# A change to a kernel

A Trainium2 kernel in raw Bass. Each change is traced through the code before it is run; then its result is given, and at the end why.

## The inputs

From the reference program:

~~~python
D_MODEL = 1024
BATCH = 1
SEQ = 512
DEPTH = 2
DEC_BATCH = 8
DEC_SEQ = 16
PAST_LEN = 256
CHUNK = 64
N_A_LAYERS = DEPTH // 2
N_B_LAYERS = DEPTH - N_A_LAYERS
MLSTM_INNER = 2 * D_MODEL
MLSTM_HEADS = 4
MLSTM_HEAD_DIM = MLSTM_INNER // MLSTM_HEADS
QKV_BLOCK = 4
CONV_WIDTH = 4
MLA_HEADS = 8
QK_NOPE_DIM = 128
QK_ROPE_DIM = 64
V_HEAD_DIM = 128
KV_LORA_RANK = 256
Q_LORA_RANK = 384
MLA_GATE_WIDTH = MLA_HEADS * V_HEAD_DIM
MLA_SCALE = 1.0 / math.sqrt(QK_NOPE_DIM + QK_ROPE_DIM)
ROPE_BASE = 10000.0
Q_BLOCK = 128
EPS = 1e-6
kernel_name = "yoco_mlstm_mla_stream_step"
~~~

The reference program's inputs, by name, type and shape:

~~~text
x_prompt: float32 [1, 512, 1024]
x_sample: float32 [8, 16, 1024]
state_mlstm_C: float32 [1, 8, 4, 512, 512]
state_mlstm_n: float32 [1, 8, 4, 512]
state_mlstm_m: float32 [1, 8, 4]
state_mlstm_conv: float32 [1, 8, 3, 2048]
cache_mla_ckv: float32 [8, 256, 256]
cache_mla_kpe: float32 [8, 256, 64]
a_norm_w: float32 [1, 1024]
a_w_in: float32 [1, 1024, 4096]
a_conv_w: float32 [1, 4, 2048]
a_conv_b: float32 [1, 2048]
a_w_q: float32 [1, 512, 4, 4]
a_w_k: float32 [1, 512, 4, 4]
a_w_v: float32 [1, 512, 4, 4]
a_w_gates: float32 [1, 6144, 8]
a_b_gates: float32 [1, 8]
a_outnorm_w: float32 [1, 2048]
a_skip: float32 [1, 2048]
a_w_out: float32 [1, 2048, 1024]
kv_norm_w: float32 [1024]
kv_w_dkv: float32 [1024, 320]
kv_latent_norm_w: float32 [256]
kv_w_uk: float32 [256, 8, 128]
kv_w_uv: float32 [256, 8, 128]
b_norm_w: float32 [1, 1024]
b_w_in: float32 [1, 1024, 1408]
b_q_norm_w: float32 [1, 384]
b_w_uq: float32 [1, 384, 1536]
b_w_out: float32 [1, 1024, 1024]
final_norm_w: float32 [1024]
~~~

## The kernel

This version passes the check below. Parts that the changes do not touch are left out, as marked.

~~~python
import math
from contextlib import ExitStack
import concourse.bass as bass
from concourse import mybir
F32 = mybir.dt.float32
BF16 = mybir.dt.bfloat16
ACT = mybir.ActivationFunctionType
ALU = mybir.AluOpType
AX_X = mybir.AxisListType.X
P = 128
SEQ, STREAMS, STEP, PAST = 512, 8, 16, 256
T = SEQ + STREAMS * STEP
TT = T // P
NP = SEQ // P
HALF = T // 2
# ... lines 16 to 21 left out
TAPS = 4
HIST = TAPS - 1
PROMPT_X = HIST + SEQ
XPW = PROMPT_X + STREAMS * (HIST + STEP)
G8 = 2 * HEADS
VG = P + G8
LAT, ROPE, QLORA = 256, 64, 384
RT, QT = LAT // P, QLORA // P
AH = 8
PAIRS = AH // 2
EPS = 1e-6
# ... lines 33 to 38 stand in the diff
V_CONV = 0
V_CB = V_CONV + NI * TAPS
V_ON = V_CB + NI
V_SK = V_ON + NI
# ... lines 43 to 47 left out
V_QN = V_LN + RT
V_N = V_QN + QT
# ... lines 50 to 74 left out
    def up(self, sem, step=1):
        self.tally(sem, step).k += 1
        return step
    def skip(self, sem, n=1, step=1):
        self.tally(sem, step).k += n
    def all(self, sem, ahead=0, step=1):
        t = self.tally(sem, step)
        v = t.value(ahead)
        return v if t.j is not None or v > 0 else None
    def next(self, sem, step=1):
        v = self.all(sem, 1, step)
        self.skip(sem, 1, step)
        return v
# ... lines 88 to 101 left out
def program(nc, i, o):
    with ExitStack() as ctx:
# ... lines 104 to 111 left out
        bank = [pb(f"bank_{n}", 512) for n in range(4)]
# ... lines 113 to 123 left out
        ident = sb("ident", [P, P])
        ones_f = sb("ones_f", [P, P])
# ... lines 126 to 148 left out
        def take(*dims):
            return shaped(cut(math.prod(dims)), dims)
        def take16(*dims):
            return shaped(cut(math.prod(dims) // 2).bitcast(BF16), dims)
        class Buffers:
            def __init__(self, stage, fill, free, bfill, bfree):
                def raised(what, which):
                    return {n: sem(f"{stage}_{what}_{n}") for n in which}
                self.fill, self.free = raised("work_filled", fill), raised("work_emptied", free)
                self.bfill, self.bfree = raised("bank_filled", bfill), raised("bank_emptied", bfree)
        A = Buffers("A", (0, 1), (0, 1), (0, 2), (0, 2))
# ... lines 160 to 163 left out
        E = Buffers("E", (0, 1), (0, 1), range(4), range(4))
# ... lines 165 to 270 left out
        lf, b_row, a_row, a2, wu_row, em_row, t_row = (take(T) for _ in range(7))
# ... lines 272 to 277 left out
        ckv = take(RT, T)
        kpe = take(T)
        cq = take(QT, T)
        rope_c, rope_s = take(T), take(T)
        swap = take(P)
        uv = take(RT, AH * P)
        pe_raw = take(T)
        rot = take(T)
# ... lines 286 to 295 stand in the diff
        osT = take(RT, AH, STREAMS, STEP)
        q0 = top[0]
        csq = take(QT, T)
        top[0] = q0
# ... lines 300 to 306 stand in the diff
        uq = pairw[:, 0:9].rearrange("p (a b) c -> p a b c", a=3)
        uk = pairw[:, 9:13].rearrange("p (a b) c -> p a b c", a=2)
        ukt = pairw[:, 13:17].rearrange("p (a b) c -> p a b c", a=2)
        qn = [take(T) for _ in range(2)]
        kn = [take(SEQ) for _ in range(2)]
# ... lines 312 to 314 left out
        pexp = [take(SEQ) for _ in range(2)]
# ... lines 316 to 318 left out
        out_sq = [take(SEQ) for _ in range(2)]
        sample_sq = take(KD, P)
        warm = take(1)
        area[0] = xb.rearrange("p a b -> p (a b)")
        top[0] = 0
# ... lines 324 to 330 stand in the diff
        def scratch_written(eng):
            for written in (v_out, k_out, z_out):
                for s in range(2):
                    eng.wait_ge(written[s], 16 * (NI // 2))
# ... lines 335 to 359 left out
        def _(sp):
# ... lines 361 to 372 left out
            for dst, name in [(wv_c, "wv"), (wk_c[:], "wk"), (bdmask[:], "bdmask")]:
                sp.dma_start(dst, i[name]).then_inc(base_in, c.up(base_in, 16))
            for dst, name in [(hist, "hist"), (wq_c[:], "wq"), (gqkv, "gqkv"), (ident[:], "ident")]:
                sp.dma_start(dst, i[name]).then_inc(const_in, c.up(const_in, 16))
            first_weights(2)
            first_weights(3)
            for dst, name in ((rowc[0:HEADS], "rows"), (n_t, "n0"), (bmask, "bmask"), (parity, "parity"), (later, "later"), (wq_rep, "wq_rep")):
                sp.dma_start(dst, i[name]).then_inc(misc_in, c.up(misc_in, 16))
# ... lines 381 to 402 left out
            def load_kv(h):
                op = sp.dma_start(vh.rearrange("p a b c -> p a (b c)"), chunks(v_dram, h, slice(0, SEQ)))
                op.then_inc(hv_in, 16)
                sp.dma_start(v_s[h % 2], chunks(v_dram, h, slice(SEQ, T))).then_inc(hv_in, 16)
# ... lines 407 to 413 left out
            def stage_b(h):
                for n in range(STEPS):
# ... lines 416 to 428 left out
                    if n == 1:
                        if h:
                            sp.wait_ge(y_ready, 2 * h)
                        sp.dma_start(zh, chunks(z_dram, h, slice(0, T))).then_inc(hz_in, 16)
# ... lines 433 to 442 left out
            for dst, src in ((o["s_n"], n_t), (o["p_n"], p_n), (o["m"], m_out[0:HEADS])):
                sp.dma_start(dst, src).then_inc(out_done, c.up(out_done, 16))
            for s in range(CS):
                sp.wait_ge(c_out[s], 16 * HEADS * STEPS // CS)
            for s in range(2):
# ... lines 448 to 454 stand in the diff
                for s in range(SLOTS):
                    load_weight((m + 1) * SLOTS + 2 * NI + s, s, C.fill[s // 2] if s % 2 == 0 else None)
            c.rounds(KD // 2, stage_c)
# ... lines 458 to 461 left out
            sp.dma_start(qz, i["query_masks"]).then_inc(misc_in, c.up(misc_in, 16))
            sp.dma_start(pairw, i["pairw"][0]).then_inc(pair_in, c.up(pair_in, 16))
# ... lines 464 to 467 left out
            sp.dma_start(o["ckv"], ckv).then_inc(out_done, c.up(out_done, 16))
            sp.wait_ge(kpe_ready, c.next(kpe_ready))
            sp.dma_start(o["kpe"], kpe[0:ROPE]).then_inc(out_done, c.up(out_done, 16))
            load_weight(at + 6, 2, Dd.fill[0])
            load_weight(at + 7, 3, Dd.fill[1])
            for p in range(PAIRS - 1):
                sp.wait_ge(pair_done, c.next(pair_done))
                sp.dma_start(pairw, i["pairw"][p + 1]).then_inc(pair_in, c.up(pair_in, 16))
                for r in range(2):
                    load_weight(at + 8 + 2 * p + r, (2 * p + r) % SLOTS, gate_mm)
            def load_keys(b):
# ... lines 479 to 481 left out
                sp.dma_start(keys[s], i["keys"][b]).then_inc(keys_in[s], c.up(keys_in[s], 16))
# ... lines 483 to 485 left out
            sp.wait_ge(E.bfill[1], PAIRS * NP)
# ... lines 487 to 501 left out
        def _(pe):
# ... lines 503 to 515 left out
            def sum_squares(bufs, w, sq_tiles, n):
                pe.wait_ge(bufs.free[w], c.all(bufs.free[w]))
                for k in range(n):
                    pe.wait_ge(squares, c.next(squares))
# ... lines 520 to 529 left out
            pe.wait_ge(squares_summed, c.next(squares_summed))
# ... lines 531 to 534 left out
            def stage_a(j, end=False):
                def to_tokens(n, s_of, q, src):
                    if (due := c.all(A.bfree[2 * q])) is not None:
                        pe.wait_ge(A.bfree[2 * q], due)
# ... lines 539 to 547 left out
                    last.then_inc(A.bfill[2 * q], c.up(A.bfill[2 * q]))
# ... lines 549 to 830 left out
            pe.wait_ge(squares_summed, c.next(squares_summed))
            c.skip(squares, KD)
            for a in range(2):
                last = mm(bank[a][:, 0:HALF], ones_f[:], gate[:, 0, a * HALF:(a + 1) * HALF], start=True, stop=True)
            last.then_inc(G.bfill[2], c.up(G.bfill[2]))
            pe.wait_ge(C.free[1], c.all(C.free[1]))
            c.skip(root, 2)
            def weights(slot):
# ... lines 839 to 849 stand in the diff
            pe.wait_ge(normed, c.all(normed, ahead=KD))
            project(Dd, 1, weights(3), xb, KD)
            mean_square(lsq, RT)
            project(Dd, 0, weights(0), xb, KD)
            for a in range(2):
                last = mm(bank[2 + a][:, 0:HALF], swap, pe_raw[:, a * HALF:(a + 1) * HALF], start=True, stop=True)
# ... lines 856 to 859 left out
            mean_square(csq, QT)
# ... lines 861 to 863 left out
            for r in range(RT):
                last = nc.tensor.transpose(bank[0][:, r * P:(r + 1) * P], ckv[:, r, SEQ:T], ident[:])
            last.then_inc(Dd.bfill[0], c.up(Dd.bfill[0]))
# ... lines 867 to 870 left out
            def sample_scores(b):
                s = b % 2
                own = keys[b % 3]
                pe.wait_ge(keys_in[b % 3], c.next(keys_in[b % 3], step=16))
                pe.wait_ge(qb_ready, c.next(qb_ready))
                pe.wait_ge(E.bfree[s], c.all(E.bfree[s]))
# ... lines 877 to 887 stand in the diff
            out_order = iter([(t, k) for t in range(2) for k in range(KD - 2)]
                             + [(t, k) for t in range(2) for k in (KD - 2, KD - 1)]
                             + [(t, k) for t in range(2, KD) for k in range(KD)])
            def out_calls(n):
                for _ in range(n):
# ... lines 893 to 912 left out
            def stage_e(p):
# ... lines 914 to 927 left out
                tokens(work[1], swap, pe_raw, True, True).then_inc(E.fill[1], c.up(E.fill[1]))
# ... lines 929 to 943 left out
                def scores(u):
# ... lines 945 to 952 left out
                    if (due := c.all(E.bfree[b])) is not None:
                        pe.wait_ge(E.bfree[b], due)
                    mm(bank[b][:, 0:n], qn[a][:, t * P:(t + 1) * P], kn[a][:, 0:n], start=True, stop=False)
                    op = mm(bank[b][:, 0:n], qz[:, a, t * P:(t + 1) * P], kz_pe[:, a, 0:n], start=False, stop=True)
                    op.then_inc(E.bfill[b], c.up(E.bfill[b]))
                    c.skip(E.bfree[b])
                def turn(u):
                    t, b = u % NP, 2 + u % 2
                    pe.wait_ge(prob_ready, c.next(prob_ready))
                    if (due := c.all(E.bfree[b])) is not None:
                        pe.wait_ge(E.bfree[b], due)
                    for s in range(t + 1):
                        last = nc.tensor.transpose(bank[b][:, s * P:(s + 1) * P], pexp[u % 2][:, s * P:(s + 1) * P], ident[:])
                    last.then_inc(E.bfill[b], c.up(E.bfill[b]))
                    c.skip(E.bfree[b])
                def outputs(a):
                    pe.wait_ge(E.bfree[2], c.all(E.bfree[2]))
                    pe.wait_ge(E.bfree[3], c.all(E.bfree[3]))
# ... lines 971 to 976 left out
                def gate_tiles(k_all):
                    for at in k_all:
# ... lines 979 to 987 left out
                        if k == KD - 1:
                            last.then_inc(gate_mm, c.up(gate_mm))
# ... lines 990 to 1004 left out
                if p == PAIRS - 1:
# ... lines 1006 to 1009 left out
            for p in range(PAIRS):
                stage_e(p)
            def sample_turn(b):
# ... lines 1013 to 1020 stand in the diff
                s = b % 2
                pe.wait_ge(E.bfree[2 + s], c.all(E.bfree[2 + s]))
                if (due := c.all(F.free[s])) is not None:
# ... lines 1024 to 1026 left out
                for r in range(RT):
                    for q in range(3):
                        lhs = keys[b % 3][:, 6 + 2 * q + r, :] if q < 2 else kv_tok[:, r * P:(r + 1) * P]
# ... lines 1030 to 1043 left out
            for s in range(2):
                pe.wait_ge(F.free[s], c.all(F.free[s]))
                pe.wait_ge(E.bfree[s], c.all(E.bfree[s]))
            for h in range(AH):
# ... lines 1048 to 1051 left out
                if h % 4 == 3:
                    last.then_inc(E.bfill[h // 4], c.up(E.bfill[h // 4]))
            for g in range(2):
                pe.wait_ge(E.bfree[2 + g], c.all(E.bfree[2 + g]))
            for t in range(KD):
                g, at = t // 4, (t % 4) * P
                for k in range(KD):
                    if t == 0 and k % 4 == 0:
                        pe.wait_ge(E.bfree[k // 4], c.all(E.bfree[k // 4], ahead=1))
                    last = mm(bank[2 + g][:, at:at + P], out_weight(t, k), og[:, k, SEQ:T], start=k == 0, stop=k == KD - 1)
                if t % 4 == 3:
                    last.then_inc(H.bfill[2 + g], c.up(H.bfill[2 + g]))
# ... lines 1064 to 1074 left out
        def _(act):
# ... lines 1076 to 1079 left out
            for k in range(KD):
                act.wait_ge(x_in[k // 2], c.all(x_in[k // 2], ahead=1, step=16))
                nc.scalar.activation(sq[:, k, :], x_a[:, k, :], ACT.Square).then_inc(squares, c.up(squares))
# ... lines 1083 to 1089 left out
            def stage_a(j):
                for s in range(2):
# ... lines 1092 to 1106 left out
                    if (due := c.all(A.bfill[2], ahead=-1)) is not None:
                        act.wait_ge(A.bfill[2], due)
# ... lines 1109 to 1119 left out
            act.wait_ge(misc_in, c.next(misc_in, step=16))
            act.wait_ge(misc_in, c.all(misc_in, ahead=5, step=16))
# ... lines 1122 to 1130 left out
            nc.scalar.activation(t_row[R], t_row[R], ACT.Ln, bias=ones_f[R, 0:1]).then_inc(softplus, c.up(softplus))
# ... lines 1132 to 1164 left out
            act.wait_ge(G.bfree[0], c.all(G.bfree[0], ahead=1))
            act.wait_ge(cols_ready, 4)
            def weights(h):
# ... lines 1168 to 1172 left out
                for t in range(NP - 1):
                    a_s = cols[:, 0, t, h:h + 1]
                    raised = exp_ready if t == NP - 2 else act_own
# ... lines 1176 to 1194 left out
            def turned(h, t):
# ... lines 1196 to 1198 left out
                for q in range(KH):
                    raised = turn_out if q == KH - 1 else act_own
# ... lines 1201 to 1203 left out
                    op.then_inc(raised, c.up(raised))
# ... lines 1205 to 1236 left out
            def stage_c(m):
                for s in range(2):
                    act.wait_ge(C.free[s], c.next(C.free[s]))
                    op = nc.scalar.activation(gate[:, m * 2 + s, :], x1[:, m * 2 + s, :], ACT.Square)
                    op.then_inc(squares, c.up(squares))
            c.rounds(KD // 2, stage_c)
            def latent(n):
# ... lines 1244 to 1246 left out
                if n < RT:
                    nc.scalar.activation(lsq[:, n, :], ckv[:, n, :], ACT.Square).then_inc(squares, c.up(squares))
            def query(n):
# ... lines 1250 to 1254 left out
                nc.scalar.activation(csq[:, n, :], cq[:, n, :], ACT.Square).then_inc(squares, c.up(squares))
# ... lines 1256 to 1277 left out
            act.wait_ge(Dd.bfill[0], c.next(Dd.bfill[0]))
            nc.scalar.activation(kv_tok, bank[0][:, 0:LAT], ACT.Copy).then_inc(tok_ready, c.up(tok_ready))
            def exponentials(bufs, b, out, n):
                act.wait_ge(max_ready, c.next(max_ready))
                op = nc.scalar.activation(out, bank[b][:, 0:n], ACT.Exp, bias=nmx[:, b:b + 1], scale=ASCALE,
                                          accum_out=rsum[:, b:b + 1])
                op.then_inc(bufs.bfree[b], c.up(bufs.bfree[b]))
            def stage_e(p):
                for w, dst in ((0, qn[0]), (1, qn[1]), (0, pe_raw)):
                    act.wait_ge(E.fill[w], c.next(E.fill[w]))
                    nc.scalar.activation(two(dst), halves(work[w]), ACT.Copy).then_inc(E.free[w], c.up(E.free[w]))
# ... lines 1289 to 1293 left out
                def keep_gate(r):
                    if p == PAIRS - 1:
                        return
                    act.wait_ge(gate_mm, c.next(gate_mm))
# ... lines 1298 to 1303 left out
                def turned(u):
                    t, b = u % NP, 2 + u % 2
                    act.wait_ge(E.bfill[b], c.next(E.bfill[b]))
                    op = nc.scalar.activation(ptm[:, 0:t + 1, t * P:(t + 1) * P],
                                              bank[b][:, 0:(t + 1) * P].rearrange("p (a b) -> p a b", b=P), ACT.Copy)
                    op.then_inc(E.bfree[b], c.up(E.bfree[b]))
# ... lines 1310 to 1321 left out
            def sample_queries(b):
                if b == 0:
                    act.wait_ge(E.free[1], 4 * PAIRS)
                op = nc.scalar.activation(qb[b % 2], qs[:, :, b].rearrange("p a h t -> p a (h t)"), ACT.Copy)
                op.then_inc(qb_ready, c.up(qb_ready))
            def sample_turned(b):
# ... lines 1328 to 1330 left out
                act.wait_ge(E.bfill[2 + s], c.next(E.bfill[2 + s]))
                op = nc.scalar.activation(pts[s].rearrange("p a b -> p (a b)"), bank[2 + s][:, 0:3 * P], ACT.Copy)
                op.then_inc(E.bfree[2 + s], c.up(E.bfree[2 + s]))
                c.skip(F.fill[s])
            def square_out(t):
                act.wait_ge(O.free[t % 2], c.next(O.free[t % 2]))
                if t > 2:
                    act.wait_ge(out_summed, t - 2)
                dst = out_sq[t % 2] if t else out_sum
# ... lines 1340 to 1349 stand in the diff
                    nc.scalar.activation(warm, eps_t[:], ACT.Sqrt).then_inc(act_own, c.up(act_own))
                sample_turned(b)
                for t in out_after.get(b, ()):
# ... lines 1353 to 1358 left out
            for g in range(2):
                act.wait_ge(H.bfree[2 + g], c.next(H.bfree[2 + g]))
                tiles = slice(4 * g, 4 * g + 4)
                op = nc.scalar.activation(sample_sq[:, tiles, :], x1[:, tiles, SEQ:T], ACT.Square)
# ... lines 1363 to 1367 left out
        def _(dve):
            c = Counts(dve)
            v = nc.vector
            def invert(out):
                dve.wait_ge(root, c.next(root))
                v.reciprocal(out, out).then_inc(dve_own, c.up(dve_own))
# ... lines 1374 to 1381 left out
            def add_square(k):
                dve.wait_ge(squares, c.next(squares))
                raised = squares_summed if k == KD - 1 else dve_own
                op = v.tensor_tensor(sq[:, 0, :], sq[:, 0, :], sq[:, k, :], ALU.add)
                op.then_inc(raised, c.up(raised))
# ... lines 1387 to 1416 left out
            def stage_a(j):
                for s in range(2):
                    n = j * 2 + s
                    if (due := c.all(A.bfill[0], ahead=-1)) is not None:
                        dve.wait_ge(A.bfill[0], due)
# ... lines 1422 to 1434 left out
                    for tap in range(1, TAPS):
# ... lines 1436 to 1439 left out
                        raised = conv_done if tap == TAPS - 1 else dve_own
                        op = v.scalar_tensor_tensor(a1, x_streams(s, tap), w, a1, ALU.mult, ALU.add)
                        op.then_inc(raised, c.up(raised))
# ... lines 1443 to 1450 left out
                    for q, (slot, ready, out) in enumerate(((vs, vs_ready, v_out), (ks, ks_ready, k_out))):
                        dve.wait_ge(A.bfill[2 * q], c.next(A.bfill[2 * q]))
# ... lines 1453 to 1457 left out
                        for m, (t, b) in enumerate(parts):
                            raised = ready if m else dve_own
                            v.tensor_copy(slot[s][:, t, :], b[:, :, 0:P]).then_inc(raised, c.up(raised))
                        dve.wait_ge(dve_own, c.all(dve_own))
                        if (due := c.all(A.bfree[0])) is not None:
                            dve.wait_ge(A.bfree[0], due)
                        if (due := c.all(A.bfree[2])) is not None:
                            dve.wait_ge(A.bfree[2], due)
                        for m, (t, b) in enumerate(parts):
                            raised = A.bfree[2 * q] if m else dve_own
                            op = v.tensor_tensor(gacc[:, t, :], gacc[:, t, :], b[:, :, P:VG], ALU.add)
                            op.then_inc(raised, c.up(raised))
# ... lines 1470 to 1476 left out
            dve.wait_ge(misc_in, c.next(misc_in, step=16))
            dve.wait_ge(misc_in, c.all(misc_in, ahead=5, step=16))
# ... lines 1479 to 1484 left out
            def keep_k(h):
                for j in range(KQ):
                    if vector_keeps(h, j):
                        q, a = divmod(j, 2)
                        dve.wait_ge(proj_mm, key_place(h, j))
                        v.tensor_copy(k_t[:, q, a * HALF:(a + 1) * HALF], keys_at(h, j)).then_inc(k_kept, 1)
# ... lines 1491 to 1496 left out
            v.tensor_tensor_scan(b_row[R], keep, lf[R], 0.0, ALU.mult, ALU.add).then_inc(dve_own, c.up(dve_own))
# ... lines 1498 to 1505 left out
            v.tensor_tensor_scan(m_row[R], reset, a2[R], FAR, ALU.add, ALU.max).then_inc(dve_own, c.up(dve_own))
# ... lines 1507 to 1564 left out
            def stream_queries(h):
                dve.wait_ge(q_out, (KH + 1) * (h + 1))
                dve.wait_ge(dve_own, c.all(dve_own))
                for par in range(2):
                    raised = qm_ready if par else dve_own
                    op = v.tensor_tensor(qm[:, :, par, :], q_t,
                                         wpar[:, par, :].unsqueeze(1).to_broadcast([P, KH, P]), ALU.mult)
                    op.then_inc(raised, c.up(raised))
            def weight_args(h):
                if h:
                    dve.wait_ge(pv_mm, TT * h - 1)
                for t in range(TT):
                    raised = dmax_ready if t == TT - 1 else dve_own
                    op = v.scalar_tensor_tensor(pt[:, OFF[t]:OFF[t] + P], mbw[:, t * P:(t + 1) * P],
                                                cols[:, 0, t, h:h + 1], later[:, t // NP, :], ALU.max, ALU.add)
                    op.then_inc(raised, c.up(raised))
# ... lines 1581 to 1591 left out
            def statistics(h, t):
# ... lines 1593 to 1596 left out
                if t == NP:
# ... lines 1598 to 1601 left out
                    v.tensor_tensor(nq[:, 1:2], nq[:, 0:1], den, ALU.add).then_inc(dve_own, c.up(dve_own))
# ... lines 1603 to 1609 left out
                v.reciprocal(own[:, 2:3], own[:, 1:2]).then_inc(dve_own, c.up(dve_own))
# ... lines 1611 to 1634 left out
            def add_skip(h, part, tile):
                dve.wait_ge(turn_out, TT * h + tile + 1)
                for q in range(KH):
                    n = h * KH + q
                    raised = y_added if q == KH - 1 else dve_own
                    v.scalar_tensor_tensor(h_t[:, q, part], xc[:, n, part], vec[:, V_SK + n:V_SK + n + 1],
                                           h_t[:, q, part], ALU.mult, ALU.add).then_inc(raised, c.up(raised))
# ... lines 1642 to 1684 left out
            def stage_c(m):
                for s in range(2):
# ... lines 1687 to 1689 left out
                    v.tensor_tensor(x, x, halves(work[s]), ALU.add).then_inc(C.free[s], c.up(C.free[s]))
# ... lines 1691 to 1695 left out
            for n, dst in enumerate((ckv[:, 0, :], ckv[:, 1, :], pe_raw)):
                w = n % 2
                dve.wait_ge(Dd.fill[w], c.next(Dd.fill[w]))
                op = v.tensor_tensor(two(dst), halves(work[w]), two(rstd[:]), ALU.mult)
                op.then_inc(Dd.free[w], c.up(Dd.free[w]))
                for k in range(4 * n, min(4 * n + 4, KD)):
                    scale_norm(xb, x1, V_BN, rstd[:], k, normed)
# ... lines 1703 to 1709 stand in the diff
                dve.wait_ge(dve_own, c.all(dve_own))
                dve.wait_ge(free, c.all(free))
                for m, (rows, out) in enumerate(outs):
                    raised = done if m == len(outs) - 1 else dve_own
                    v.tensor_tensor(out[rows], pe_raw[rows], rot[rows], ALU.add).then_inc(raised, c.up(raised))
            dve.wait_ge(rope_mm, c.next(rope_mm))
            for a in range(2):
                part = slice(a * HALF, (a + 1) * HALF)
                op = v.tensor_tensor(rot[:, part], bank[2 + a][:, 0:HALF], rope_s[:, part], ALU.mult)
                op.then_inc(dve_own, c.up(dve_own))
            v.tensor_tensor(pe_raw, pe_raw, rope_c, ALU.mult).then_inc(dve_own, c.up(dve_own))
            dve.wait_ge(dve_own, c.all(dve_own))
            v.tensor_tensor(kpe, pe_raw, rot, ALU.add).then_inc(kpe_ready, c.up(kpe_ready))
            invert(qrstd)
            for k in range(QT):
                scale_norm(cq, cq, V_QN, qrstd, k, cq_ready if k == QT - 1 else dve_own)
            def row_max(bufs, b, n):
                dve.wait_ge(bufs.bfill[b], c.next(bufs.bfill[b]))
                v.reduce_max(mx[:, b:b + 1], bank[b][:, 0:n], AX_X).then_inc(dve_own, c.up(dve_own))
                dve.wait_ge(dve_own, c.all(dve_own))
                op = v.tensor_scalar(nmx[:, b:b + 1], mx[:, b:b + 1], -ASCALE, None, ALU.mult)
                op.then_inc(max_ready, c.up(max_ready))
            def probabilities(bufs, b, rows):
                dve.wait_ge(bufs.bfree[b], c.next(bufs.bfree[b]))
# ... lines 1734 to 1739 stand in the diff
                for a in range(2):
                    w = 1 - a
                    if a:
# ... lines 1743 to 1746 left out
                v.tensor_tensor(pe_raw, pe_raw, rope_c, ALU.mult).then_inc(dve_own, c.up(dve_own))
                v.tensor_tensor(two(rot), halves(work[1]), two(rope_s), ALU.mult).then_inc(E.free[1], c.up(E.free[1]))
                dve.wait_ge(dve_own, c.all(dve_own))
                dve.wait_ge(E.free[1], c.all(E.free[1]))
                for a, rows in enumerate((slice(0, ROPE), slice(ROPE, P))):
                    raised = qz_ready if a else dve_own
                    v.tensor_tensor(qz[rows, a, :], pe_raw[rows], rot[rows], ALU.add).then_inc(raised, c.up(raised))
# ... lines 1754 to 1759 left out
                for n in range(4):
                    a, r = divmod(n, RT)
                    raised = (pair_done, dve_own, dve_own, E.free[1])[n]
                    op = v.tensor_copy(qs[:, r, :, p * 2 + a, :], own_tiles(work[1][:, n * P:(n + 1) * P]))
                    op.then_inc(raised, c.up(raised))
# ... lines 1765 to 1773 left out
                for u in range(2 * NP):
                    row_max(E, u % 2, (u % NP + 1) * P)
                    if u == 0:
                        c.skip(E.fill[0])
                    else:
                        probabilities(E, (u - 1) % 2, pexp[(u - 1) % 2][:, 0:((u - 1) % NP + 1) * P])
                    if u == NP + 1:
# ... lines 1781 to 1787 stand in the diff
            def add_out(t):
                w = t % 2
                dve.wait_ge(O.fill[w], c.next(O.fill[w]))
                x = x1[:, t, 0:SEQ]
                op = v.tensor_tensor(x, x, work[1][:, w * SEQ:(w + 1) * SEQ], ALU.add)
                op.then_inc(O.free[w], c.up(O.free[w]))
            def keep_sample(b):
                s = b % 2
                dve.wait_ge(F.fill[s], c.next(F.fill[s]))
# ... lines 1797 to 1806 stand in the diff
            add_out(KD - 2)
            keep_sample(STREAMS - 1)
            add_out(KD - 1)
            for g in range(2):
                dve.wait_ge(E.bfill[g], c.next(E.bfill[g]))
                tiles = slice(4 * g, 4 * g + 4)
                op = v.tensor_tensor(og[:, tiles, SEQ:T], bank[g][:, :].rearrange("p (a b) -> p a b", b=P),
                                                 gate[:, tiles, SEQ:T], ALU.mult)
                op.then_inc(E.bfree[g], c.up(E.bfree[g]))
            def add_sample(g):
                dve.wait_ge(H.bfill[2 + g], c.next(H.bfill[2 + g]))
                x = x1[:, 4 * g:4 * g + 4, SEQ:T]
                op = v.tensor_tensor(x, x, bank[2 + g][:, :].rearrange("p (a b) -> p a b", b=P), ALU.add)
                op.then_inc(H.bfree[2 + g], c.up(H.bfree[2 + g]))
# ... lines 1821 to 1826 left out
            v.reciprocal(rstd[:, prompt], rstd[:, prompt]).then_inc(dve_own, c.up(dve_own))
# ... lines 1828 to 1835 left out
            v.reciprocal(rstd[:, sample], rstd[:, sample]).then_inc(dve_own, c.up(dve_own))
# ... lines 1837 to 1840 left out
        def _(pool):
            c = Counts(pool)
            g = nc.gpsimd
            g.memset(eps_t[:], EPS).then_inc(pool_own, c.up(pool_own))
            g.memset(ones_f[:], 1.0).then_inc(ones_ready, c.up(ones_ready))
            pool.wait_ge(base_in, c.all(base_in, ahead=3, step=16))
            g.tensor_scalar(wk_s[:], wk_c[:], KSCALE, None, ALU.mult).then_inc(pool_own, c.up(pool_own))
            pool.wait_ge(pool_own, c.all(pool_own))
            for n in range(NI):
                for q, w in enumerate((wv_c, wk_s[:, 0:NI])):
                    op = g.tensor_tensor(basis[:, q, n, 0:P].rearrange("p (a b) -> p a b", b=4), bdmask[:],
                                         w[:, n].unsqueeze(1).to_broadcast([P, 32, 4]), ALU.mult)
                    raised = basis_ready if q else pool_own
                    op.then_inc(raised, c.up(raised))
            pool.wait_ge(misc_in, 16 * 6)
            pool.wait_ge(pool_own, c.all(pool_own))
            g.tensor_tensor(wqk, wq_rep, wk_s[:, 0:NI].unsqueeze(2).to_broadcast([P, NI, 4, 4]),
                            ALU.mult).then_inc(pool_own, c.up(pool_own))
            pool.wait_ge(pool_own, c.all(pool_own))
            g.tensor_tensor(wqk[:, :, :, 0:2], wqk[:, :, :, 0:2], wqk[:, :, :, 2:4],
                            ALU.add).then_inc(pool_own, c.up(pool_own))
            pool.wait_ge(pool_own, c.all(pool_own))
            pool.wait_ge(basis_ready, NI)
            g.tensor_tensor(wk_s[:, 0:NI], wqk[:, :, :, 0], wqk[:, :, :, 1], ALU.add).then_inc(pool_own, c.up(pool_own))
            pool.wait_ge(pool_own, c.all(pool_own))
            def stage_a(j):
                for s in range(2):
                    n = j * 2 + s
                    pool.wait_ge(tap0, c.next(tap0))
                    g.tensor_copy(tails[:, n, 0, :], xin[s][:, SEQ:PROMPT_X]).then_inc(pool_own, c.up(pool_own))
# ... lines 1871 to 1876 left out
            def head_basis(h):
                if h:
                    pool.wait_ge(proj_mm, PROJ * h)
                for n, (out, w) in enumerate(((bdk, wk_s), (bdq, wq_c))):
                    for q in range(KH):
                        raised = bd_ready if n == 1 and q == KH - 1 else pool_own
                        op = g.tensor_tensor(out[:, q, :].rearrange("p (a b) -> p a b", b=4), bdmask[:],
                                             w[:, h * KH + q, :].unsqueeze(1).to_broadcast([P, 32, 4]), ALU.mult)
                        op.then_inc(raised, c.up(raised))
            def inverse_root(h, t):
                own = tiny[:, t]
                pool.wait_ge(var_ready, TT * h + t + 1)
                g.tensor_tensor(own[:, 4:5], own[:, 3:4], half_neg, ALU.pow).then_inc(pool_own, c.up(pool_own))
                pool.wait_ge(pool_own, c.all(pool_own))
                g.tensor_tensor(own[:, 5:6], own[:, 4:5], own[:, 2:3], ALU.mult).then_inc(pool_own, c.up(pool_own))
                pool.wait_ge(pool_own, c.all(pool_own))
                op = g.tensor_scalar(own[:, 6:7], mv[:, t, 0:1], own[:, 5:6], -1.0, ALU.mult, ALU.mult)
                op.then_inc(pow_ready, 1)
            def add_k(h, t):
# ... lines 1896 to 1898 left out
                else:
                    pool.wait_ge(pool_own, c.all(pool_own))
                    first = kwsum
                raised = kwsum_ready if t == NP - 1 else pool_own
                g.tensor_tensor(kwsum, first, kh[:, :, t, :], ALU.add).then_inc(raised, c.up(raised))
            def gated(h, part, n):
                pool.wait_ge(hz_in, 16 * (h + 1))
                pool.wait_ge(y_added, 2 * h + n)
                tiles = slice(h * KH, (h + 1) * KH)
# ... lines 1908 to 1911 left out
            for h in range(HEADS):
# ... lines 1913 to 1923 left out
                gated(h, slice(0, SEQ), 1)
                inverse_root(h, NP)
            gated(HEADS - 1, slice(SEQ, T), 2)
            c.skip(squares, KD)
            pool.wait_ge(squares, c.next(squares))
            c.skip(squares_summed)
            for k in range(1, KD):
                pool.wait_ge(squares, c.next(squares))
                raised = squares_summed if k == KD - 1 else pool_own
# ... lines 1933 to 1942 stand in the diff
                g.tensor_copy(kz_pe[rows, a], kpe[rows, 0:SEQ]).then_inc(raised, c.up(raised))
            pool.wait_ge(out_squared, c.next(out_squared))
            for t in range(1, KD):
                pool.wait_ge(out_squared, c.next(out_squared))
                op = g.tensor_tensor(out_sum, out_sum, out_sq[t % 2], ALU.add)
                op.then_inc(out_summed, c.up(out_summed))
                pool.wait_ge(out_summed, c.all(out_summed))
def _tiles(a, k):
    return a.reshape(k, P, -1).transpose(1, 0, 2)
def _lay_out(np, x):
    f = np.float32
    at = lambda name: np.asarray(x[name])
    tokens = np.concatenate([at("x_prompt").reshape(SEQ, D), at("x_sample").reshape(STREAMS * STEP, D)])
    col = lambda a: np.asarray(a).reshape(-1, P).T
# ... lines 1957 to 1984 left out
    stream_of = token // STEP
    after = token[:, None] > token[None, :]
# ... lines 1987 to 1998 left out
    cos = np.tile(np.cos(ang), (4, 1)).astype(f)
    sin = np.tile(np.concatenate([-np.sin(ang), np.sin(ang)]), (2, 1)).astype(f)
    swap = np.zeros((P, P), f)
    swap[(token // ROPE) * ROPE + (token + half) % ROPE, token] = 1.0
    uq = at("b_w_uq")[0].reshape(QT, P, PAIRS, 2, P + ROPE)
    nope = uq[..., :P].transpose(2, 1, 3, 0, 4)
    rope = uq[..., P:].transpose(2, 1, 0, 3, 4).reshape(PAIRS, P, 1, QT, P)
    uk = at("kv_w_uk")
    uk_a = uk.reshape(RT, P, PAIRS, 2, P).transpose(2, 1, 3, 0, 4)
    uk_t = uk.transpose(2, 1, 0).reshape(P, PAIRS, 2, RT, P).transpose(1, 0, 2, 3, 4)
    pairw = np.concatenate([np.concatenate([nope, rope], axis=2).reshape(PAIRS, P, 9, P),
                            uk_a.reshape(PAIRS, P, 4, P), uk_t.reshape(PAIRS, P, 4, P)], axis=2)
    ckv_c, kpe_c = at("cache_mla_ckv"), at("cache_mla_kpe")
    keys_t = ckv_c.transpose(0, 2, 1).reshape(STREAMS, RT, P, 2, P).transpose(0, 2, 1, 3, 4).reshape(STREAMS, P, 4, P)
# ... lines 2013 to 2020 stand in the diff
    key_masks[0:NP] = np.where(in_block & late[None, :], FAR, 0.0)[:, 0:SEQ]
    query_masks = np.zeros((2, P, T), f)
    for a, row in ((0, ROPE), (1, 0)):
        query_masks[a, row:row + NP] = in_block & ~late[None, :]
    query_masks = query_masks.transpose(1, 0, 2)
    return {
# ... lines 2027 to 2033 stand in the diff
        "s_c": (HEADS * STEPS, P, 4, HD), "p_c": (HEADS * KH, P, HD), "s_n": (P, HEADS, KH, STREAMS),
        "p_n": (P, HEADS, KH), "m": (HEADS, 1 + STREAMS)}
def kernel(**inputs):
    import numpy as np
# ... lines 2038 to 2040 left out
    arrays = {f"in_{n}": np.ascontiguousarray(a) for n, a in _lay_out(np, inputs).items()}
    i = {n[3:]: nc.dram_tensor(n, a.shape, mybir.dt.from_np(a.dtype), kind="ExternalInput").ap()
# ... lines 2043 to 2046 left out
    y, ckv, kpe, conv, s_c, p_c, s_n, p_n, m = (np.asarray(r[f"out_{n}"]) for n in
                                                ("y", "ckv", "kpe", "conv", "s_c", "p_c", "s_n", "p_n", "m"))
    y = y.transpose(2, 1, 0).reshape(T, D)
    ckv = ckv.transpose(2, 1, 0).reshape(T, LAT)
    kpe = kpe.T
# ... lines 2052 to 2062 left out
~~~

## The check

Each version is built for the chip and then run in the instruction-level simulator with its race detector on. The run must end, and the outputs must be finite and agree with the reference within bounds. A version can fail by a data race, a semaphore race, a deadlock, NaN or inf, wrong values, a read of memory that it has not written, or a refusal by the build. The simulator fills memory that was never written with NaN and refuses most reads of bytes that still belong to an earlier tile. The race detector takes semaphore waits and drains, with what follows from them, as order. Queue order serves between TensorE's matmuls and transposes, except in the row-tile case below; on another engine it does not order a compute instruction's write after an earlier compute instruction's read, whatever the distance. It also counts as data races, when nothing orders them, two engines on one PSUM bank and 32-partition quadrant, reads included; two matmuls from different row tiles of one tiling mode into one bank and quadrant; and two Pool instructions in which different Q7 cores both read or both write the same 16 partitions, the cores being counted from each operand's start partition. A wait on an engine's compute instruction covers its earlier compute instructions. Most reads of SBUF or PSUM bytes last written under another tensor's name are refused, padding included.

## Change 1, to the kernel above

~~~diff
--- before.py
+++ after.py
@@ -33,6 +33,7 @@
 KSCALE = float(HD) ** -0.5
 ASCALE = float(128 + ROPE) ** -0.5
 FAR = -1e30
+OWN = PAST + STEP
 SLOTS = 4
 CS = 4
 STEPS = 2 * KH
@@ -286,10 +287,8 @@
         lsq = take(QT, T)
         kv_tok = take(LAT)
         lrstd, qrstd = take(T), take(T)
-        ones16 = take16(P)
-        own_keys = take16(STREAMS, P)
-        mask_rows = take(STREAMS * P)
         kz_pe = take(2, SEQ)
+        keys_c = take(10, P)
         k0 = top[0]
         xk = take(KD, T)
         top[0] = k0
@@ -300,7 +299,6 @@
         qs = take(3, STREAMS, AH, STEP)
         assert top[0] == k0 + KD * T
         mx, nmx, rsum, rinv = take(2), take(2), take(2), take(2)
-        keys_c = take(10, P)
         area[0] = xc[:].rearrange("p a b -> p (a b)")
         top[0] = 0
         pairw = take(17, P)
@@ -324,7 +322,8 @@
         keys = [take(10, P) for _ in range(2)] + [keys_c]
         qb = [take(3, P) for _ in range(2)]
         pts = [take(3, P) for _ in range(2)]
-        pexp_f = [take(3 * P) for _ in range(2)]
+        pexp_f = [take(OWN) for _ in range(2)]
+        own_pad = [take(2 * P - STEP) for _ in range(2)]
         def leave(c):
             c.eng.drain().then_inc(stage_left, 1)
             c.eng.wait_ge(stage_left, 4)
@@ -448,7 +447,7 @@
                 sp.wait_ge(cp_out[s], 16 * HEADS * KH // 2)
             sp.wait_ge(out_done, c.all(out_done, step=16))
             sp.wait_ge(y_ready, 2 * HEADS)
-            for dst, name in ((rope_c, "cos"), (rope_s, "sin"), (swap, "swap"), (uv, "uv"), (mask_rows[0:1], "masks"),
+            for dst, name in ((rope_c, "cos"), (rope_s, "sin"), (swap, "swap"), (uv, "uv"),
                               (kz_pe[ROPE:P, 0], "key_masks"), (kz_pe[0:ROPE, 1], "key_masks")):
                 sp.dma_start(dst, i[name]).then_inc(misc_in, c.up(misc_in, 16))
             def stage_c(m):
@@ -839,11 +838,11 @@
                 pe.wait_ge(w_in[slot], c.next(w_in[slot], step=16))
                 return lambda k: ring[:, slot, k, :]
             def mean_square(sq_tiles, n):
-                for k in range(n):
-                    pe.wait_ge(squares, c.next(squares))
-                    for a in range(2):
-                        last = mm(bank[a][:, 0:HALF], ones_f[:], sq_tiles[:, k, a * HALF:(a + 1) * HALF],
-                                  start=k == 0, stop=k == n - 1)
+                pe.wait_ge(squares_summed, c.next(squares_summed))
+                c.skip(squares, n)
+                for a in range(2):
+                    last = mm(bank[a][:, 0:HALF], ones_f[:], sq_tiles[:, 0, a * HALF:(a + 1) * HALF],
+                              start=True, stop=True)
                 last.then_inc(G.bfill[3], c.up(G.bfill[3]))
             project(Dd, 1, weights(1), xk, KD)
             project(Dd, 0, weights(2), xk, KD)
@@ -877,11 +876,11 @@
                 for r in range(RT):
                     mm(bank[s][:, 0:PAST], qb[s][:, r, :], own[:, 2 * r:2 * r + 2, :], start=r == 0, stop=False)
                 mm(bank[s][:, 0:PAST], qb[s][:, 2, :], own[:, 4:6, :], start=False, stop=True)
+                mine = slice(SEQ + b * STEP, SEQ + (b + 1) * STEP)
                 for r in range(RT):
-                    mm(bank[s][:, PAST:PAST + P], qb[s][:, r, :], ckv[:, r, SEQ:T], start=r == 0, stop=False)
-                mm(bank[s][:, PAST:PAST + P], qb[s][:, 2, :], kpe[:, SEQ:T], start=False, stop=False)
-                mm(bank[s][:, PAST:PAST + P], ones16[0:1, :], own_keys[0:1, b, :],
-                                    start=False, stop=True).then_inc(E.bfill[s], c.up(E.bfill[s]))
+                    mm(bank[s][:, PAST:OWN], qb[s][:, r, :], ckv[:, r, mine], start=r == 0, stop=False)
+                mm(bank[s][:, PAST:OWN], qb[s][:, 2, :], kpe[:, mine],
+                   start=False, stop=True).then_inc(E.bfill[s], c.up(E.bfill[s]))
                 c.skip(E.bfree[s])
             def out_weight(t, k):
                 return ring[:, (2 + t) % SLOTS, k, :] if t < SLOTS else out_w[:, t - SLOTS, k, :]
@@ -1013,8 +1012,9 @@
                 s = b % 2
                 pe.wait_ge(prob_ready, c.next(prob_ready))
                 pe.wait_ge(E.bfree[2 + s], c.all(E.bfree[2 + s]))
-                for q in range(3):
-                    last = nc.tensor.transpose(bank[2 + s][:, q * P:(q + 1) * P], pexp_f[s][:, q * P:(q + 1) * P], ident[:])
+                at = (STREAMS - 1 - b) * STEP
+                for q, part in enumerate((pexp_f[s][:, 0:P], pexp_f[s][:, P:2 * P], own_pad[s][:, at:at + P])):
+                    last = nc.tensor.transpose(bank[2 + s][:, q * P:(q + 1) * P], part, ident[:])
                 last.then_inc(E.bfill[2 + s], c.up(E.bfill[2 + s]))
                 c.skip(E.bfree[2 + s])
             def sample_outputs(b):
@@ -1340,10 +1340,10 @@
                 nc.scalar.activation(dst, x1[:, t, 0:SEQ], ACT.Square).then_inc(out_squared, c.up(out_squared))
             for p in range(PAIRS):
                 stage_e(p)
-            exponentials(E, 0, pexp_f[0], 3 * P)
+            exponentials(E, 0, pexp_f[0], OWN)
             for b in range(STREAMS):
                 if b + 1 < STREAMS:
-                    exponentials(E, (b + 1) % 2, pexp_f[(b + 1) % 2], 3 * P)
+                    exponentials(E, (b + 1) % 2, pexp_f[(b + 1) % 2], OWN)
                 if b + 2 < STREAMS:
                     sample_queries(b + 2)
                 if b == STREAMS - 1:
@@ -1703,7 +1703,7 @@
             invert(lrstd)
             for k in range(RT):
                 scale_norm(ckv, ckv, V_LN, lrstd, k, lat_ready if k == RT - 1 else dve_own)
-            dve.wait_ge(misc_in, 16 * 14)
+            dve.wait_ge(misc_in, 16 * 13)
             def rotate(outs, done, free):
                 v.tensor_tensor(two(rot), halves(work[1]), two(rope_s), ALU.mult).then_inc(dve_own, c.up(dve_own))
                 v.tensor_tensor(pe_raw, pe_raw, rope_c, ALU.mult).then_inc(free, c.up(free))
@@ -1734,6 +1734,14 @@
                 v.reciprocal(rinv[:, b:b + 1], rsum[:, b:b + 1]).then_inc(dve_own, c.up(dve_own))
                 dve.wait_ge(dve_own, c.all(dve_own))
                 v.tensor_scalar(rows, rows, rinv[:, b:b + 1], None, ALU.mult).then_inc(prob_ready, c.up(prob_ready))
+            def own_probabilities(s):
+                dve.wait_ge(E.bfree[s], c.next(E.bfree[s]))
+                v.reciprocal(rinv[:, s:s + 1], rsum[:, s:s + 1]).then_inc(dve_own, c.up(dve_own))
+                dve.wait_ge(dve_own, c.all(dve_own))
+                for n, (dst, part) in enumerate(((own_pad[s][:, P - STEP:P], slice(PAST, OWN)), (pexp_f[s][:, 0:PAST], slice(0, PAST)))):
+                    raised = prob_ready if n else dve_own
+                    op = v.tensor_scalar(dst, pexp_f[s][:, part], rinv[:, s:s + 1], None, ALU.mult)
+                    op.then_inc(raised, c.up(raised))
             def stage_e(p):
                 c.skip(E.fill[1])
                 c.skip(E.free[1])
@@ -1781,7 +1789,7 @@
                         outputs(0)
                 probabilities(E, 1, pexp[1])
                 if p == PAIRS - 1:
-                    row_max(E, 0, 3 * P)
+                    row_max(E, 0, OWN)
                 outputs(1)
             for p in range(PAIRS):
                 stage_e(p)
@@ -1797,10 +1805,14 @@
                 op = v.tensor_copy(osT[:, :, :, b, :],
                                    work[0][:, s * SEQ:s * SEQ + LAT].rearrange("p (a h t) -> p a h t", a=RT, t=STEP))
                 op.then_inc(F.free[s], c.up(F.free[s]))
-            probabilities(E, 0, pexp_f[0])
+            dve.wait_ge(gate_mm, 2 * (PAIRS - 1))
+            for s in range(2):
+                v.memset(own_pad[s], 0.0).then_inc(dve_own, c.up(dve_own))
+            dve.wait_ge(dve_own, c.all(dve_own))
+            own_probabilities(0)
             for b in range(STREAMS - 1):
-                row_max(E, (b + 1) % 2, 3 * P)
-                probabilities(E, (b + 1) % 2, pexp_f[(b + 1) % 2])
+                row_max(E, (b + 1) % 2, OWN)
+                own_probabilities((b + 1) % 2)
                 for t in out_after.get(b, ()):
                     add_out(t)
                 keep_sample(b)
@@ -1933,10 +1945,16 @@
                 g.tensor_tensor(gate[:, 0, :], gate[:, 0, :], gate[:, k, :], ALU.add).then_inc(raised, c.up(raised))
                 if k < KD - 1:
                     pool.wait_ge(pool_own, c.all(pool_own))
-            pool.wait_ge(misc_in, 16 * 14)
-            op = g.tensor_copy(own_keys[0:1].rearrange("p a b -> p (a b)"), mask_rows[0:1])
-            op.then_inc(pool_own, c.up(pool_own))
-            g.memset(ones16[0:1], 1.0).then_inc(pool_own, c.up(pool_own))
+            def sum_pairs(tiles, n):
+                pool.wait_ge(squares, c.next(squares))
+                for k in range(1, n):
+                    pool.wait_ge(squares, c.next(squares))
+                    raised = squares_summed if k == n - 1 else pool_own
+                    g.tensor_tensor(tiles[:, 0, :], tiles[:, 0, :], tiles[:, k, :], ALU.add).then_inc(raised, c.up(raised))
+                    if k < n - 1:
+                        pool.wait_ge(pool_own, c.all(pool_own))
+            sum_pairs(lsq, RT)
+            sum_pairs(csq, QT)
             pool.wait_ge(kpe_ready, c.next(kpe_ready))
             for a, rows in enumerate((slice(0, ROPE), slice(ROPE, P))):
                 raised = masks_ready if a else pool_own
@@ -2013,8 +2031,6 @@
     kpe_t = np.concatenate([kpe_c, kpe_c], axis=2).transpose(0, 2, 1).reshape(STREAMS, P, 2, P)
     by_token = ckv_c.reshape(STREAMS, 2, P, RT, P).transpose(0, 2, 1, 3, 4).reshape(STREAMS, P, 4, P)
     keys = np.concatenate([keys_t, kpe_t, by_token], axis=2)
-    own_keys = np.where(stream_of[None, :] == np.arange(STREAMS)[:, None], 0.0, FAR)
-    masks = own_keys.reshape(1, -1).astype(f)
     block_of, late = np.arange(T) // P, np.arange(T) % P >= ROPE
     in_block = block_of[None, :] == np.arange(NP)[:, None]
     key_masks = np.zeros((ROPE, SEQ), f)
@@ -2027,7 +2043,7 @@
         "x": _tiles(tokens.T, KD), "stream": stream, "vec": vec, "wq": padded(compact("a_w_q")), "wq_rep": wq_rep,
         "wk": padded(compact("a_w_k")), "wv": compact("a_w_v"), "gqkv": gqkv, "hist": hist, "rows": rows,
         "later": later, "parity": parity, "bmask": bmask, "c0": c0, "n0": n0, "cos": cos, "sin": sin, "swap": swap,
-        "uv": _tiles(at("kv_w_uv").reshape(LAT, AH * P), RT), "pairw": pairw, "keys": keys, "masks": masks, "key_masks": key_masks, "query_masks": query_masks, "ident": np.eye(P, dtype=f),
+        "uv": _tiles(at("kv_w_uv").reshape(LAT, AH * P), RT), "pairw": pairw, "keys": keys, "key_masks": key_masks, "query_masks": query_masks, "ident": np.eye(P, dtype=f),
         "bdmask": (np.arange(32)[None, :, None] == (token // 4)[:, None, None]).astype(f) * np.ones((1, 1, 4), f),
     }
 _OUT = {"y": (P, KD, T), "ckv": (P, RT, T), "kpe": (ROPE, T), "conv": (P, NI, 1 + STREAMS, HIST),
~~~

### Trace

1. The diff, hunk by hunk.
- `OWN = PAST + STEP` = 272.
- `ones16`, `own_keys` and `mask_rows` are removed; `keys_c` moves up, ahead of `k0`.
- The old `keys_c` line is removed.
- `pexp_f` shrinks from 384 to 272 columns; new `own_pad`, two tiles of 240 columns, in the area `xb`.
- SP loses the `masks` DMA: one increment less on `misc_in`.
- PE `mean_square` waits on `squares_summed`, skips `squares`, multiplies tile 0 only into `bank[0]`, `bank[1]`.
- PE `sample_scores` writes `bank[s][:, 256:272]` from the stream's own 16 keys; the mask matmul goes.
- PE `sample_turn` takes its third transpose from `own_pad[s][:, at:at + P]`.
- ACT `exponentials` width becomes 272.
- DVE wait on `misc_in` goes from 16*14 to 16*13.
- DVE gains `own_probabilities`.
- DVE `row_max` width becomes 272.
- DVE waits on `gate_mm`, clears `own_pad`, calls `own_probabilities`.
- Pool loses its `misc_in` wait and two mask instructions, gains `sum_pairs` on `lsq` and `csq`.
- The host drops `masks` (two hunks).

2. DVE's wait on `misc_in`. SP issues 6 DMAs, then the list of 7 (old) or 6 (new), then `qz`. Old total 6+7+1 = 14, new total 13. The constant equals the full total, `qz` included, in both versions. No further `misc_in` DMA is printed, so the wait is met only when all have landed.

3. Pool's removed wait `pool.wait_ge(misc_in, 16 * 14)`. Did it guard more than `mask_rows`? Pool later writes `kz_pe[rows, a]`, in the partitions the `key_masks` DMAs leave free. It first waits on `kpe_ready`, raised by DVE's `kpe` add, which stands after `dve.wait_ge(misc_in, 16 * 13)`. The order survives through DVE.

4. `squares` and `squares_summed`. ACT raises `squares` 8 times at the start, 8 in `stage_c`, 2 for `lsq`, 3 for `csq`: total 21 with KD = 8. Pool skips 8, waits 8 times (to 16), then `sum_pairs(lsq, 2)` waits 17, 18 and `sum_pairs(csq, 3)` waits 19, 20, 21. For `squares_summed`: DVE raises 1; Pool does `c.skip(squares_summed)`, raises 2 for `gate`, 3 for `lsq`, 4 for `csq`. PE waits 1, 2, then 3 and 4 in `mean_square`. The counts agree.

5. Order inside `sum_pairs`. For `csq`: k=1 writes tile 0 and raises `pool_own`; `pool.wait_ge(pool_own, c.all(pool_own))` follows since 1 < 2; k=2 raises `squares_summed`. For `lsq` there is one add. All operands start at partition 0 in SBUF, legal on Pool, each core on its own partitions. The removed `pool_own` increments are counted by Pool's own tally. The summed squares equal the earlier accumulated matmuls up to rounding.

6. Is there a cycle through Pool? Pool waits `squares` 21 before `kpe_ready`. PE order: `mean_square(lsq)`, project, swap matmul (`rope_mm`), further lines left out, `mean_square(csq)`. `csq` squares need PE projections that precede `mean_square(csq)`. If PE waited on `masks_ready` before those, Pool would block; lines 856 to 859 are left out. `kz_pe` is first read in the printed code in `scores`, in `stage_e`, far later. The `kz_pe` copies need `kpe_ready`, which DVE raises before `invert(qrstd)`. The printed lines form no cycle.

7. Bank protection in `mean_square`. The wait for 3 follows ACT's `lsq` squares through Pool, so it covers what the old waits on `squares` 17 and 18 covered; likewise 4 covers 21. The matmuls start later than before, never earlier.

8. Reuse of `csq` and `lsq` bytes. `top[0] = q0` lays `qs` over `csq`. DVE writes `qs` in `stage_e`, after `invert(qrstd)`, which waits on `root`. By the names, `root` follows `G.bfill[3]`, raised by the matmul that waited on `squares_summed` 4; the ACT line linking them is left out. Pool's last access to `csq` is thus ahead of the first `qs` write.

9. Space. In the first area 64 + 512 + 1024 = 1600 words are freed; `keys_c` (1280 words) only moves, so the total falls by 1600. The assert holds `top[0] == k0 + KD * T` relative to `k0`. Offsets stay whole words. In `xb`: old use 2·1280 + 2·384 + 2·384 + 768 = 4864; new use 4096 + 544 + 480 = 5120, which is KD·T = 8·640 = 5120. If `xb` is KD×T fp32 words the fit is exact; its definition is left out. The move of `keys_c` is within the first area and does not alter this sum.

10. Shifted buffers. `kz_pe`, `keys_c`, `xk` and the rest now overlie different earlier-stage bytes. `kz_pe` sits where DMA targets of the same list sat, loaded after the same waits (`c_out`, `cp_out`, `out_done`, `y_ready`). `keys_c` is loaded later still. The writer of `xk` and the stage barrier `leave` calls are left out.

11. `own_pad` occupies words 4640 to 5120 of `xb`, which PE reads in `gate_tiles`. Is the memset ordered after those reads? `dve.wait_ge(gate_mm, 2 * (PAIRS - 1))` waits for 6. SP loads six gate weights before the pair loop and two inside it, 8 in all, matching KD gate tiles; two are released through `Dd.fill`, and `keep_gate` returns early when `p == PAIRS - 1`, so ACT counts 2·3 = 6 increments of `gate_mm`. Six is therefore the last gate matmul, if PE also skips the last pair; lines 990 to 1004 are left out. Should it not skip, the memset still stands after DVE's `row_max(E, 0, OWN)`, which follows `sample_scores(0)`, whose `keys[0]` and `qb[0]` already overwrite `xb` and so must follow the gate reads. Both readings order the memset.

12. Memset against its neighbours. `dve.wait_ge(dve_own, c.all(dve_own))` stands between the memsets and `own_probabilities(0)`, ordering the write to columns 112:128.

13. `own_probabilities`. The wait on `E.bfree[s]` follows ACT's Exp into `pexp_f[s]` and `rsum`. The first multiply reads 256:272 and writes `own_pad`; the second works in place on 0:256; the two share only a read of `rinv`. `prob_ready` rides on the second and covers the first. The added `dve_own` increment is included in the next `c.all(dve_own)` in `row_max`.

14. Overwrite of `own_pad[s]` for stream b+2 against PE's transpose for b. The write follows `exponentials` for b+2, issued in ACT trip b+1, after `sample_turned(b)` waited on `E.bfill[2 + s]` in trip b; that increment rides on the `own_pad` transpose. For b=0: trip 0 holds the wait, trip 1 issues Exp for stream 2. ACT's overwrite of 256:272 follows DVE's read through `prob_ready`, the transpose and that same wait. `rinv[:, s]` is rewritten after the same chain.

15. Window values. b=0: at=112, columns 112:240, data at window places 0:16. b=3: at=64, data at 48:64. b=7: at=0, data at 112:128. The data lands at 16b, the rows of stream b in `kv_tok`; the rest is zero from the memset. The highest column is 240, in bounds.

16. Scores. The second group in `bank[s]` uses `start` after the first group has ended; data in 0:256 stays. Three matmuls of 16 columns end with `stop`. `row_max` and Exp read 0:272, all written. The old mask left exactly these 16 keys, so the softmax is unchanged.

17. No fault follows from the printed lines. The riskiest new access is the memset of `own_pad` over `xb`, closed by `dve.wait_ge(gate_mm, 2 * (PAIRS - 1))`. Lesser risks lie in unseen lines: the exact fit in `xb` and the shifted overlays. The version is expected to pass.

Verdict before the run: it passes the check (chance of passing: 77 in 100).

### Result

The version failed with a data race.

~~~text
RaceCondition: Serialization hazard (Pool instruction with Q7 core 4 reading SBUF partitions 64-79 then Pool instruction with Q7 core 0 reading SBUF partitions 64-79): the earlier instruction is Pool instruction #213 and engine Pool is only synchronized with Pool instructions through #212 when the current instruction issues; two Q7 cores both reading, or both writing, the same 16 SBUF partitions at the same time can corrupt data and hang the Pool engine (seen on trn2 hardware). Make the Pool engine wait for the earlier instruction's completion before it issues the current one.
Earlier instruction:
I-5950 :  PL TensorTensor wait:S[squares]>=21 out=[dt.float32@arena_set+31744:[[36976, 128], [1, 640]]] in=[dt.float32@arena_set+31744:[[36976, 128], [1, 640]], dt.float32@arena_set+33024:[[36976, 128], [1, 640]]] op=AluOpType.add  update:S[squares_summed]++1
Current instruction:
I-5953 :  PL TensorCopy out=[dt.float32@arena_set+2394368:[[36976, 64], [1, 512]]] in=[dt.float32@arena_set+2383104:[[36976, 64], [1, 512]]]  update:S[masks_ready]++1
~~~

## Trying a fix

The message names two Pool reads of partitions 64-79. I-5950 is the k=2 add of `sum_pairs(csq, QT)`, the instruction #213; it starts at partition 0, so core 4 reads 64-79. I-5953 is the `kz_pe` copy for a=1: 2383104 - 64*36976 = 16640, so `kpe` starts at partition 64 and core 0 reads 64-79. `kpe_ready` follows DVE's work behind `mean_square(lsq, RT)`, hence the add of `lsq`, #212, but not that of `csq`. Change 1 set this off with `sum_pairs(csq, QT)`: its last add raises `squares_summed`, and no Pool wait follows it. A repair must make Pool wait for 4 on `squares_summed` (1 from DVE, 3 from Pool) before the copies. Directly after the call is closest; the `lsq` add has the same cores as its successor.

~~~diff
--- before.py
+++ after.py
@@ -1956,4 +1956,5 @@
             sum_pairs(lsq, RT)
             sum_pairs(csq, QT)
+            pool.wait_ge(squares_summed, c.all(squares_summed))
             pool.wait_ge(kpe_ready, c.next(kpe_ready))
             for a, rows in enumerate((slice(0, ROPE), slice(ROPE, P))):
~~~

Pool's tally of `squares_summed` is 4 at that place: one skipped for DVE and three raised by Pool. The wait therefore covers #213 before either `kz_pe` copy issues. It needs no other engine beyond what the add already needed, so it adds no cycle, and it takes no space. The remaining risk is a second fault that this one hid, chiefly in the sample stage: `own_pad` over `xb`, or the shifted buffers of left-out lines. Chance of passing: 87 in 100.

The patched version passed the check.

The run confirms that Pool's wait for `squares_summed` >= 4 closes the fault; the patched version was not run on a chip. The patch cures it, giving up overlap of the last add with the a=0 copy, whose cores match. "the add of `lsq`, #212" is false: the k=1 `csq` add lies between `lsq` and #213. "no Pool wait follows it": one on `kpe_ready` does. "A repair must make Pool wait for 4 on `squares_summed`" is too strict: a wait on a chain that follows that increment would serve as well. The `kpe_ready` chain rests partly on left-out ACT lines.

## Why change 1 failed

The deciding rule comes from the check: two Q7 cores must not both read the same 16 partitions unordered. The Trainium skill, "GPSIMD Engine Reference", agrees that consecutive Pool instructions are no barrier.

In the earlier kernel the last 128-partition add, on `gate`, preceded `kpe_ready` through PE's `squares_summed` wait. The mask instructions that followed touched partition 0 only. The message reports harm on trn2.

The trace in hindsight. Step 5 stopped short: "All operands start at partition 0 in SBUF, legal on Pool, each core on its own partitions." That is true of the adds, but the step checked order only among them and never compared the last add with the Pool instructions after it. The loop `for a, rows in enumerate((slice(0, ROPE), slice(ROPE, P)))` is printed directly below, and the check's description counts cores from each operand's start partition.

Step 6 held the missing fact, that DVE raises `kpe_ready` "before `invert(qrstd)`", but used it only against a cycle. Step 3 is right about the `key_masks` DMAs and stopped there.

Step 17, "No fault follows from the printed lines", is false. The counts in steps 2, 4, 9 and 15 recount correctly. Step 10 is wrong in part: the new `kz_pe` (1024 words) lies over the old `ones16` (64) and `own_keys` (512), which Pool wrote, and over only 448 words of `mask_rows`, a DMA target; this did no harm. The memset and the exact fit in `xb`, named as risks, stand unchanged in the patched version.

To carry over. When a Pool instruction is added, compare its operands' start partitions with those of the Pool instructions before and after it. Where they differ and both instructions read, or both write, the same partitions, even on different tensors, check that Pool, before it issues the later of the two, waits on the earlier one's own increment or on a chain that follows it, or drains.
